# A change to a kernel

A Trainium2 kernel in raw Bass. Each change is traced through the code before it is run; then its result is given, and at the end why.

## The inputs

From the reference program:

~~~python
D_MODEL = 1024
BATCH = 1
SEQ = 128
DEPTH = 4
DEC_BATCH = 1
DEC_SEQ = 256
PAST_LEN = 128
GRID_W = 64
N_MIXERS = 3
N_ATTN_LAYERS = (DEPTH + 2) // 3
N_CONV_LAYERS = (DEPTH + 1) // 3
N_HGRN_LAYERS = DEPTH // 3
N_MOD = 9
N_NORMS = 6
D_FF = 2816
FFN_RES = 0.5
ATTN_HEADS = 16
ATTN_KV_HEADS = 4
ATTN_GROUPS = ATTN_HEADS // ATTN_KV_HEADS
HEAD_DIM = 64
ATTN_DIM = ATTN_HEADS * HEAD_DIM
WINDOW = 128
BLOCK = 128
ATTN_SCALE = HEAD_DIM ** -0.5
ROPE_BASE = 10000.0
ROPE_PAIRS_PER_AXIS = HEAD_DIM // 4
CONV_WIDTH = 3
HGRN_HEADS = 8
HGRN_DK = 128
HGRN_DV = D_MODEL // HGRN_HEADS
HGRN_FD = HGRN_HEADS * HGRN_DK
CHUNK = 16
EPS = 1e-6
kernel_name = 'hybrid_diffusion_prefix_trunk_step'
_drawn_inputs = setup_inputs
def setup_inputs(seed: int = 0) -> dict:
    key = jax.random.key(seed)
    ks = jax.random.split(key, 24)
    nrm = lambda k, shape, s: jax.random.normal(k, shape, jnp.float32) * s
    D = D_MODEL
    qkv_dim = ATTN_DIM + 2 * ATTN_KV_HEADS * HEAD_DIM
    return {
        'x_prompt': nrm(ks[0], (BATCH, SEQ, D), 1.0),
        'x_sample': nrm(ks[1], (DEC_BATCH, DEC_SEQ, D), 1.0),
        'cache_k': nrm(ks[2], (DEC_BATCH, N_ATTN_LAYERS, PAST_LEN, ATTN_KV_HEADS, HEAD_DIM), 1.0),
        'cache_v': nrm(ks[3], (DEC_BATCH, N_ATTN_LAYERS, PAST_LEN, ATTN_KV_HEADS, HEAD_DIM), 1.0),
        'state_hgrn': nrm(ks[4], (DEC_BATCH, N_HGRN_LAYERS, 2, HGRN_HEADS, HGRN_DK, HGRN_DV), 0.5),
        'c': nrm(ks[5], (DEC_BATCH, D), 1.0),
        'c_ctx': nrm(ks[6], (D,), 1.0),
        'w_ada': nrm(ks[7], (DEPTH, D, N_MOD * D), 0.5 * D ** -0.5),
        'b_ada': nrm(ks[8], (DEPTH, N_MOD * D), 0.01),
        'norm_g': 1.0 + nrm(ks[9], (DEPTH, N_NORMS, D), 0.05),
        'w_ffn_in': nrm(ks[10], (DEPTH, 2, D, 2 * D_FF), D ** -0.5),
        'w_ffn_out': nrm(ks[11], (DEPTH, 2, D_FF, D), D_FF ** -0.5),
        'w_attn_qkv': nrm(ks[12], (N_ATTN_LAYERS, D, qkv_dim), D ** -0.5),
        'w_attn_o': nrm(ks[13], (N_ATTN_LAYERS, ATTN_DIM, D), ATTN_DIM ** -0.5),
        'attn_sink': nrm(ks[14], (N_ATTN_LAYERS, ATTN_HEADS), 1.0),
        'w_conv_in': nrm(ks[15], (N_CONV_LAYERS, D, 3 * D), D ** -0.5),
        'conv_w': nrm(ks[16], (N_CONV_LAYERS, CONV_WIDTH, D), CONV_WIDTH ** -0.5),
        'conv_b': nrm(ks[17], (N_CONV_LAYERS, D), 0.01),
        'w_conv_out': nrm(ks[18], (N_CONV_LAYERS, D, D), D ** -0.5),
        'w_hgrn_in': nrm(ks[19], (N_HGRN_LAYERS, D, 3 * HGRN_FD + 2 * D), D ** -0.5),
        'hgrn_lb': nrm(ks[20], (2, DEPTH, HGRN_FD), 1.0),
        'hgrn_norm_g': 1.0 + nrm(ks[21], (N_HGRN_LAYERS, HGRN_DV), 0.05),
        'w_hgrn_out': nrm(ks[22], (N_HGRN_LAYERS, D, D), D ** -0.5),
    }
def setup_inputs(seed=0):
    import zlib
    import numpy as np
    out = dict(_drawn_inputs(seed))
    spreads = {}
    factors = {'state_hgrn': 8.0, 'attn_sink': 8.0, 'conv_b': 22.205, 'hgrn_norm_g': 17.066}
    for name, (base, spread) in spreads.items():
        noise = np.random.default_rng([zlib.crc32(name.encode()), seed]).standard_normal(out[name].shape)
        drawn = base * np.exp(spread * noise) if base else spread * noise
        out[name] = jnp.asarray(drawn.astype(out[name].dtype))
    for name, factor in factors.items():
        out[name] = (out[name] * factor).astype(out[name].dtype)
    return out
~~~

## The kernel

This version passes the check below. Parts that the changes do not touch are left out, as marked.

~~~python
from contextlib import ExitStack
import numpy as np
import concourse.bass as bass
from concourse import mybir
F32 = mybir.dt.float32
F32R = mybir.dt.float32r
I32 = mybir.dt.int32
ALU = mybir.AluOpType
ACT = mybir.ActivationFunctionType
AX_X = mybir.AxisListType.X
P = 128
D = 1024
DC = D // P
TP, TS = 128, 256
T = TP + TS
# ... lines 16 to 20 left out
HEADS, KVH, HD = 16, 4, 64
# ... lines 22 to 26 left out
HT = 11
SLOT = HT * P
ADA_COLS = 2 * P
LEVELS = 7
CREDIT = 4
# ... lines 32 to 37 stand in the diff
CORE_AT = 6
def host_constants():
    ident = np.eye(P, dtype=np.float32)
    sel = np.zeros((P, 8), np.float32)
    for q in range(4):
# ... lines 43 to 60 left out
        for kt in range(2):
# ... lines 62 to 80 left out
def build(nc, ins, outs, n_sub=12):
# ... lines 82 to 88 left out
    def at_a(f):
        return 0 if f == 0 else 3 * f - 1 if f <= FC - 3 else 56 + 2 * (f - FC + 3)
# ... lines 91 to 128 left out
    for s in range(N_SUB):
        mine, srcs = ffn_blocks(s) if sub_kind[s] == "ffn" else mixer_blocks(s)
        first_block.append(len(blocks))
        at = len(blocks)
        for ph in mine:
            ph.block0, ph.use0 = at, list(uses)
            at += 4 * ph.groups
            if ph.kind != "qkv":
                uses = [u + (ph.groups if ph.kind != "hgrn" else
                             sum(hgrn_bank(p) == j for p in range(4 * ph.groups))) for j, u in enumerate(uses)]
        in_blocks.append(at - len(blocks))
        use_end.append(list(uses))
        phases.append(mine)
        blocks += srcs
    first_block.append(len(blocks))
    def n_blocks(s):
        return first_block[s + 1] - first_block[s]
    def ffn_number(s):
        return sub_kind[:s].count("ffn")
# ... lines 148 to 175 stand in the diff
    def mod_cols(u):
        return slice(u * DC, (u + 1) * DC)
    def norm_col(s, post):
        return (s // 3 * N_NORMS + (s % 3) * 2 + post) * DC
    at = [16544]
    end_of_sbuf = 229344
    def place(name, shape, dt, offset=None):
        size = int(np.prod(shape[1:])) * 4
        size = (size + 31) // 32 * 32
        if offset is None:
            offset = at[0]
            at[0] += size
            assert at[0] <= end_of_sbuf, (name, at[0])
        return nc.alloc_sbuf_tensor_at(name, shape, dt, offset=offset)
# ... lines 190 to 203 left out
    h_end = at[0]
    raw = place("raw", [P, RAW, D], F32)
    w_hi = place("w_hi", [P, RING, D], F32R)
    w_lo = place("w_lo", [P, RING, D], F32R)
    x_at = at[0]
    at[0] += 67584
    x_end = at[0]
    o_hi = place("o_hi", [P, DC, T], F32R, x_at)
    o_lo = place("o_lo", [P, DC, T], F32R, x_at + 4 * DC * T)
    h2_hi = place("h2_hi", [P, H2, T], F32R, x_at)
    h2_lo = place("h2_lo", [P, H2, T], F32R, x_at + 4 * H2 * T)
    span = (x_at + 2 * 4 * DC * T, x_end)
    put = pool_of(span)
    og = put("og", [P, 2, D])
# ... lines 218 to 223 stand in the diff
    ada_raw = place("ada_raw", [P, DC // 2, D], F32)
    ring_end = at[0]
    g_rows = place("g_rows", [P, 2, D], F32)
    tmp = place("tmp", [P, 4, T], F32)
    junk = [tmp[:, :, :].rearrange("p a b -> p (a b)")[:, n * D // 2:(n + 1) * D // 2] for n in range(3)]
    ada_rows = place("ada_rows", [P, ADA_COLS], F32)
    base_k = place("base_k", [P, P + 40], F32)
    ident, sel, quad = base_k[:, 0:P], base_k[:, P:P + 8], base_k[:, P + 8:P + 40]
    ones = place("ones", [P, P], F32)
    mod = place("mod", [P, DEPTH * N_MOD * DC, 2], F32)
    b_cols = place("b_cols", [P, DEPTH * N_MOD * DC], F32)
    g_cols = place("g_cols", [P, DEPTH * N_NORMS * DC], F32)
    misc = place("misc", [P, 113], F32)
    CW, CB, CC, CX, LB, NG = 0, 24, 32, 40, 48, 112
    cond = place("cond", [P, DC, 32], F32)
    s_cols = place("s_cols", [P, DC, 2], F32)
    g_out = place("g_out", [P, 2, DC], F32)
    small = place("small", [P, 32], F32)
# ... lines 242 to 244 left out
    free_at = at[0]
    g_dram = nc.dram_tensor("g_dram", [N_SUB, 2, DC, P], F32, kind="Internal").ap()
    psum_stack = ExitStack()
    psum = [psum_stack.enter_context(nc.psum_tensor(f"bank{n}", [P, 512], F32)) for n in range(8)]
    sem_stack = ExitStack()
    def sem(name):
        return sem_stack.enter_context(nc.semaphore(name))
    raw_landed = [sem(f"raw_landed{n}") for n in range(RAW)]
    w_hi_made, w_lo_made, block_done = sem("w_hi_made"), sem("w_lo_made"), sem("block_done")
    bank_free = [sem(f"bank_free{n}") for n in range(4)]
# ... lines 255 to 261 stand in the diff
    g_written, g_landed = sem("g_written"), sem("g_landed")
    acc_done, squares_made, og_made, o_var_made, o_r_made = (
        sem("acc_done"), sem("squares_made"), sem("og_made"), sem("o_var_made"), sem("o_r_made"))
    h_lo_last, y_made, y_var_made, y_r_made, hn_made, hn_turned = (
        sem("h_lo_last"), sem("y_made"), sem("y_var_made"), sem("y_r_made"), sem("hn_made"), sem("hn_turned"))
    hf_low, hf_high = sem("hf_low"), sem("hf_high")
    h_low_made, h_high_made, h_lo_made = sem("h_low_made"), sem("h_high_made"), sem("h_lo_made")
    consts_in, consts_set = sem("consts_in"), sem("consts_set")
    vec_in, x_in = sem("vec_in"), sem("x_in")
    turn_done, turn_copied_v, turn_copied_a = sem("turn_done"), sem("turn_copied_v"), sem("turn_copied_a")
    cond_made = sem("cond_made")
    out_stored = sem("out_stored")
    def stores_until(s):
        return 2 * sub_kind[:s].count("attn")
    def need(eng, signal, n):
        if n > 0:
            eng.wait_ge(signal, n)
# ... lines 279 to 285 left out
    mix_hi_made, o_lo_made = sem("mix_hi_made"), sem("o_lo_made")
# ... lines 287 to 296 left out
    vt = put("vt", [P, NT, KVH * HD])
    pt2 = put("pt2", [P, KEYS])
    kc = put("kc", [P, KVH, P])
    vc = put("vc", [P, KVH * HD])
# ... lines 301 to 308 left out
    pt = [pt01[:, 0, :], pt01[:, 1, :], pt2[:, :]]
# ... lines 310 to 322 left out
    attn_in, attn_turned, attn_turn_copied = sem("attn_in"), sem("attn_turned"), sem("attn_turn_copied")
    rope_rot, k_dup_done, k_dup_copied = sem("rope_rot"), sem("k_dup_done"), sem("k_dup_copied")
    rope_cos, rope_sin, rope_add = sem("rope_cos"), sem("rope_sin"), sem("rope_add")
    sink8_made, score_done, score_read, neg_made = sem("sink8_made"), sem("score_done"), sem("score_read"), sem("neg_made")
    prob_made, soft_step, p_normed, pt_done = sem("prob_made"), sem("soft_step"), sem("p_normed"), sem("pt_done")
    pt_copied_v, pt_copied_a, pv_done = sem("pt_copied_v"), sem("pt_copied_a"), sem("pv_done")
    qkv_taken = sem("qkv_taken")
# ... lines 330 to 334 left out
    conv_step = sem("conv_step")
# ... lines 336 to 353 left out
    DECAYS = [2 * T - (2 * T >> lv) - T for lv in range(1, LEVELS + 2)]
# ... lines 355 to 357 left out
    SCORE, BYTOKEN, OUT = 2, 4, 6
# ... lines 359 to 372 left out
    def per_slot(name):
        return [sem(f"{name}{z}") for z in range(2)]
    mask_in, lb_step, sig_made = sem("mask_in"), sem("lb_step"), sem("sig_made")
# ... lines 376 to 388 left out
    def sp_core_start(sp, s):
        if sub_kind[s] == "attn":
            a = attn_number(s)
            sp.wait_ge(sums_made, sum_number[units_end[s - 1] - 1])
# ... lines 393 to 396 left out
            sp.dma_start(vc[:, :], W["cache_v"][0, a].rearrange("s g d -> s (g d)")).then_inc(attn_in, 16)
            sp.dma_start(sink[:, :], W["attn_sink"][a:a + 1, :].to_broadcast([P, HEADS])).then_inc(attn_in, 16)
        elif sub_kind[s] == "hgrn":
            sp_hgrn_start(sp, s)
    def sp_core(sp, s):
        if sub_kind[s] == "attn":
# ... lines 403 to 405 left out
            sp.dma_start(outs["new_v"][0, a].rearrange("s g d -> s (g d)"), vt[:, 0, :]).then_inc(out_stored, 16)
# ... lines 407 to 421 left out
    def pe_attn(pe, s, first_two, in_block, out_part):
        mm = nc.tensor.matmul
# ... lines 424 to 431 left out
        def turn_values():
            pe.wait_ge(qkv_taken, taken + 5)
            pe.wait_ge(k_dup_copied, KVH * (a + 1))
            for n in range(NT + 1):
                for c in range(2):
                    src = qkv[:, DC + 2 + c, n * P:(n + 1) * P] if n < NT else qkv[:, DC + c, 0:P]
                    at = 2 * (n % 2) + c
# ... lines 439 to 441 left out
        def dup(g):
# ... lines 443 to 446 left out
            else:
                pe.wait_ge(qkv_taken, taken + 2)
                pe.wait_ge(k_dup_copied, KVH * a + g - 1)
            mm(psum[4 + (g + 1) % 2][:, 0:T], dup_m[g % 2], qkv[:, DC + g // 2, :], start=True,
               stop=True).then_inc(k_dup_done, 1)
        def rotate(n):
# ... lines 453 to 460 left out
            mm(psum[rope_bank(n)][:, 0:TS], stat, qkv[:, src, TP:T], start=True, stop=True).then_inc(rope_rot, 1)
        def scores(j):
            g = 2 * j // (HEADS // KVH)
            pe.wait_ge(rope_add, ROPE * a + Q_AT[j] + 1)
            pe.wait_ge(k_dup_copied, KVH * a + g + 1)
            if j == 0:
                pe.wait_ge(qkv_taken, taken + 5)
            else:
                pe.wait_ge(score_read, HEADS * a + 2 * j)
# ... lines 470 to 475 left out
            for x, half in enumerate(halves):
                mm(psum[2 * x][:, TS:T], q[x][1], kc[half, g, :], start=True, stop=True)
            for x, half in enumerate(halves):
                mm(psum[2 * x + 1][:, TS:T], q[x][2], kc[half, g, :], start=True, stop=True)
            for x, half in enumerate(halves):
                mm(psum[2 * x][:, T:T + P], q[x][0], kd[half, g, 0:TP], start=True, stop=True).then_inc(score_done, 1)
        def turn_probs(h):
            n = HEADS * a + h
# ... lines 484 to 486 left out
            else:
                pe.wait_ge(pt_copied_v, n)
                pe.wait_ge(pt_copied_a, n)
            for k in range(KT_ALL):
# ... lines 491 to 519 stand in the diff
        dup(0)
        pe.wait_ge(qkv_taken, taken + 1)
        rotate(0)
        rotate(1)
        in_block(b0 + 3, qkv_bank(3))
# ... lines 525 to 532 left out
        scores(0)
        for j in range(DC - 1):
            pe.wait_ge(rope_sin, ROPE * a + FIRST_ROPES + j - (1 if j == 0 else 0))
            in_block(b0 + FIRST_ROPES + j, 7)
            if j == 0:
# ... lines 538 to 546 stand in the diff
        turn_probs(HEADS - 4)
        values(DC - 3)
        turn_probs(HEADS - 3)
        pe.wait_ge(score_read, HEADS * (a + 1))
        out_part(0, range(2))
        turn_probs(HEADS - 2)
        out_part(1, range(2))
        values(DC - 2)
        turn_probs(HEADS - 1)
        out_part(2, range(2))
        values(DC - 1)
        for c in range(DRAIN):
            out_part(c, range(2, NT))
    def act_attn(act, s, split):
        A = nc.scalar.activation
        a, mi, b0 = attn_number(s), mixer_number(s), first_block[s]
        def take(p):
            act.wait_ge(block_done, b0 + p + 1)
            A(qkv[:, QKV_CHUNKS[p], :], psum[qkv_bank(p)][:, 0:T], ACT.Copy).then_inc(qkv_taken, 1)
        def copy_cache():
            act.wait_ge(attn_turned, 3 * a + 1)
            A(kc[:, :, :].rearrange("p g s -> p (g s)"), psum[4][:, :], ACT.Copy).then_inc(attn_turn_copied, 1)
        def copy_values():
            act.wait_ge(attn_turned, 3 * a + 2)
            A(vt[:, 0:2, :].rearrange("p n d -> p (n d)"), psum[4][:, :], ACT.Copy).then_inc(attn_turn_copied, 1)
            act.wait_ge(attn_turned, 3 * a + 3)
            A(vt[:, 2, :], psum[5][:, 0:2 * P], ACT.Copy).then_inc(attn_turn_copied, 1)
            A(k_new[:, :], psum[5][:, 2 * P:4 * P], ACT.Copy).then_inc(attn_turn_copied, 1)
        def copy_key(g):
            act.wait_ge(k_dup_done, KVH * a + g + 1)
            A(kd[:, g, :], psum[4 + (g + 1) % 2][:, 0:T], ACT.Copy).then_inc(k_dup_copied, 1)
        def copy_probs(h):
            act.wait_ge(pt_done, HEADS * a + h + 1)
            if h >= 3:
                act.wait_ge(pv_done, DC * a + (h - 3) // 2 + 1)
            A(pt[h % 3][:, 0:512], psum[4][:, :], ACT.Copy).then_inc(pt_copied_a, 1)
            if h % 2 == 0:
                A(pt[h % 3][:, 512:KEYS], psum[5][:, 0:KEYS - 512], ACT.Copy).then_inc(pt_copied_v, 1)
        def probs(h):
            act.wait_ge(neg_made, HEADS * a + h + 1)
            if h >= 3:
                act.wait_ge(pt_done, HEADS * a + h - 2)
# ... lines 589 to 594 left out
        def output(c):
            act.wait_ge(pv_done, DC * a + c + 1)
            act.wait_ge(o_lo_made, DC * mi + c - 1 + CREDIT)
            A(tmp[:, 2 + c % 2, :], psum[6][:, 0:T], ACT.Copy)
            A(o_hi[:, c, :], psum[6][:, 0:T], ACT.Copy).then_inc(mix_hi_made, 1)
# ... lines 600 to 636 left out
    def dve_attn(dve, s, split):
        V = nc.vector
        a, b0 = attn_number(s), first_block[s]
        def rope(n):
            dve.wait_ge(rope_rot, ROPE * a + n + 1)
            V.tensor_tensor(rope_tmp[:, n % 2, :], psum[rope_bank(n)][:, 0:TS], sin_t, ALU.mult).then_inc(rope_sin, 1)
            dve.wait_ge(rope_cos, ROPE * a + n + 1)
            dve.wait_ge(rope_sin, ROPE * a + n + 1)
            V.tensor_tensor(rope_dst(n), rope_dst(n), rope_tmp[:, n % 2, :], ALU.add).then_inc(rope_add, 1)
        def maxima(h):
# ... lines 647 to 658 left out
            V.tensor_scalar(soft[:, x, 3:6], soft[:, x, 0:3], -SCALE, None, ALU.mult).then_inc(neg_made, 1)
        def copy_probs(h):
            dve.wait_ge(pt_done, HEADS * a + h + 1)
            if h >= 3:
                dve.wait_ge(pv_done, DC * a + (h - 3) // 2 + 1)
            V.tensor_copy(pt[h % 3][:, 512:KEYS], psum[5][:, 0:KEYS - 512]).then_inc(pt_copied_v, 1)
        def normalize(h):
            n, x = HEADS * a + h, h % 2
            dve.wait_ge(prob_made, n + 1)
            V.tensor_tensor(soft[:, x, 12:15], soft[:, x, 6:9], soft[:, x, 9:12], ALU.add).then_inc(soft_step, 1)
# ... lines 669 to 702 left out
    def gp_attn(gp, s):
        G = nc.gpsimd
        a, mi = attn_number(s), mixer_number(s)
        def cosine(n):
            kind, i = ROPE_ORDER[n]
            gp.wait_ge(rope_rot, ROPE * a + n + 1)
            if kind == "k":
                gp.wait_ge(k_dup_copied, KVH * a + i + 1)
# ... lines 711 to 725 left out
        A = nc.scalar.activation
# ... lines 727 to 733 left out
        V = nc.vector
# ... lines 735 to 803 left out
    def pe_hgrn(pe, s, first_two, in_block, out_part):
        mm = nc.tensor.matmul
# ... lines 806 to 865 left out
        def end_state(z, i):
            pe.wait_ge(kt_copied[z], i + 1)
            vt = values_of(2 * i + z)
# ... lines 869 to 872 left out
        def output(z, i):
# ... lines 874 to 877 left out
            out, vt, x, sc = psum[OUT + z], values_of(2 * i + z), far_scores(2 * i + z), hg_q[:, 2 * i + z, :]
# ... lines 879 to 946 left out
        A = nc.scalar.activation
        act.wait_ge(lb_step, 2)
        A(lb_exp[:, :, :, :], lb_exp[:, :, :, :], ACT.Exp).then_inc(lb_step, 1)
    def act_hgrn(act, s, split):
        A = nc.scalar.activation
# ... lines 952 to 964 left out
        def keys(z, i):
            need(act, kr_turned[z], i)
            for d in range(DIRS):
                evacuated(act, s, SLOTS * i + 2 + 2 * d + z)
                A(hg_kr[z][:, d, :], hg_f[d][:, 2 * i + z, :], ACT.Identity, bias=ones[:, 0:1],
                  scale=-1.0).then_inc(k_init[z], 1)
# ... lines 971 to 975 left out
        def values(z, i):
            act.wait_ge(v_turned[z], i + 1)
            A(hg_v[:, 2 * i + z, :], psum[BYTOKEN + z][:, 0:T], ACT.Copy).then_inc(vt_copied[z], 1)
# ... lines 979 to 1034 left out
    def dve_lower_bound(dve):
        V = nc.vector
        row = misc[:, LB:LB + DIRS * DEPTH * HG].rearrange("p (d l c) -> p d l c", d=DIRS, l=DEPTH)
        def cols(n):
# ... lines 1039 to 1054 left out
    def dve_hgrn(dve, s, split):
        V = nc.vector
        mi = mixer_number(s)
        ph = phases[s][0]
        def evacuate(p):
# ... lines 1060 to 1068 left out
            elif kind == "q":
                V.scalar_tensor_tensor(out=hg_q[:, h, :], in0=bank, scalar=P ** -0.5, in1=sig,
                                       op0=ALU.mult, op1=ALU.mult).then_inc(freed, 1)
            else:
                V.tensor_tensor(hg_g[:, h, :], bank, sig, ALU.mult).then_inc(freed, 1)
        def queries(z, i):
            need(dve, o_done[z], i)
            evacuated(dve, s, SLOTS * i + 4 + z)
            for d in range(DIRS):
                V.tensor_tensor(hg_qp[z][:, d, :], hg_q[:, 2 * i + z, :], hg_f[d][:, 2 * i + z, :],
                                ALU.mult).then_inc(q_step[z], 1)
        def level(z, i, lv):
# ... lines 1081 to 1085 left out
            for d in range(DIRS):
                part = halves(hg_qp[z][:, d, :], 1 << lv)[:, :, 1 - d]
                V.tensor_tensor(part, part, decay(z, d, h, lv, d), ALU.mult).then_inc(q_step[z], 1)
# ... lines 1089 to 1095 left out
        def far(z, i):
# ... lines 1097 to 1099 left out
            for d in range(DIRS):
                part = hg_qp[z][:, d, (2 - d) * P:(3 - d) * P]
                at = DECAYS[LEVELS - 1] + 1 + d
                V.tensor_scalar(part, part, hg_t[z][:, d, at:at + 1], None, ALU.mult).then_inc(q_step[z], 1)
        def gate(z, i):
# ... lines 1105 to 1108 left out
            V.scalar_tensor_tensor(out=tmp[:, 2 + z, :], in0=psum[OUT + z][:, 0:T], scalar=misc[:, NG:NG + 1],
                                   in1=hg_g[:, h, :], op0=ALU.mult, op1=ALU.mult).then_inc(o_gated[z], 1)
        def norm_variance(z, i):
            dve.wait_ge(o_var[z], i + 1)
            V.tensor_scalar(hg_r[z][:, 0:NT], psum[OUT + z][:, T:T + NT], 1.0 / P, EPS, ALU.mult,
                            ALU.add).then_inc(var_read[z], 1)
        def norm_diagonal(z, i):
            dve.wait_ge(root_made[z], i + 1)
            V.tensor_tensor(hg_v[:, 2 * i + z, :].rearrange("p (t q) -> p t q", t=NT),
                            ident.unsqueeze(1).to_broadcast([P, NT, P]),
                            hg_r[z][:, 4:4 + NT].unsqueeze(2).to_broadcast([P, NT, P]),
                            ALU.mult).then_inc(o_dg_made[z], 1)
        def norm_output(z, i):
            dve.wait_ge(o_spread[z], i + 1)
            dve.wait_ge(o_gated[z], i + 1)
            V.tensor_tensor(tmp[:, 2 + z, :], psum[OUT + z][:, 0:T], tmp[:, 2 + z, :], ALU.mult).then_inc(o_step[z], 1)
# ... lines 1125 to 1162 left out
    def gp_hgrn_core(gp, s):
# ... lines 1164 to 1166 left out
        def level(z, i, lv):
# ... lines 1168 to 1172 left out
            if lv == 0:
                for d in range(DIRS):
                    f = hg_f[d][:, h, :].rearrange("p (n two) -> p n two", two=2)
                    G.tensor_tensor(hg_t[z][:, d, 0:DECAYS[1]], f[:, :, 0], f[:, :, 1],
                                    ALU.mult).then_inc(t_step[z], 1)
            else:
                gp.wait_ge(t_step[z], T_STEPS * i + 1 + lv)
                t = hg_t[z][:, :, DECAYS[lv - 1]:DECAYS[lv]].rearrange("p d (n two) -> p d n two", two=2)
                G.tensor_tensor(hg_t[z][:, :, DECAYS[lv]:DECAYS[lv + 1]], t[:, :, :, 0], t[:, :, :, 1],
                                ALU.mult).then_inc(t_step[z], 1)
            for d in range(DIRS):
                part = halves(hg_kr[z][:, d, :], 1 << lv)[:, :, d]
                G.tensor_tensor(part, part, decay(z, d, h, lv, 1 - d), ALU.mult).then_inc(k_step[z], 1)
# ... lines 1186 to 1206 left out
    blk = block_ctx.__enter__()
# ... lines 1208 to 1220 left out
    @blk.sync
    def _(sp):
        def load_block(b):
            need(sp, w_lo_made, b - RAW + 1)
            src = blocks[b]
            dst = raw[:, b % RAW, :]
            if len(src.shape) == 3:
                dst = dst.rearrange("p (k n) -> p k n", n=P)
            sp.dma_start(dst, src).then_inc(raw_landed[b % RAW], 16)
        def load_ada(u, k):
            n = slab_number[u, k]
# ... lines 1232 to 1238 stand in the diff
            sp.dma_start(g_dram[s].rearrange("g c p -> p (g c)"), g_out[:, :, :].rearrange("p g c -> p (g c)"),
                         allow_slow_non_contiguous=True).then_inc(g_written, 16)
        def read_gains(s):
            sp.wait_ge(g_written, 16 * (s + 1))
            need(sp, og_made, 2 * NT * s)
            src = g_dram[s:s + 1].rearrange("s g c p -> s (g c p)").to_broadcast([P, 2 * D])
            sp.dma_start(g_rows[:, :, :].rearrange("p g d -> p (g d)"), src).then_inc(g_landed, 16)
        def sub_layer(s):
            b0 = first_block[s]
            slabs = {}
            if sub_kind[s] == "ffn":
                for f in range(FC):
                    for n, slab in enumerate(slabs_at(s, f)):
                        slabs.setdefault(at_a(f) + 3 + n, []).append(slab)
            for b in range(n_blocks(s)):
                if s > 0 or b >= 4:
                    load_block(b0 + b)
                for u, k in slabs.get(b, ()):
                    if s > 0 and sub_kind[s - 1] == "attn":
                        sp.wait_ge(pv_done, DC * (attn_number(s - 1) + 1))
                    load_ada(u, k)
# ... lines 1260 to 1270 left out
            if sub_kind[s] == "attn":
                sp_core(sp, s)
                sp.wait_ge(prob_made, HEADS * (attn_number(s) + 1))
                sp.wait_ge(pt_done, HEADS * attn_number(s) + HEADS - 1)
# ... lines 1275 to 1303 left out
    def _(pe):
        mm = nc.tensor.matmul
# ... lines 1306 to 1361 left out
        def out_block(s, c, b, tiles=range(NT)):
            pe.wait_ge(w_lo_made, b + 1)
            out_ready(s, c)
            hi, lo = moving_out(s, c)
# ... lines 1366 to 1377 left out
        def out_tail(s, chunks, b):
# ... lines 1379 to 1381 left out
            for t in range(NT):
                for n, i in late_last if t == 0 else order:
# ... lines 1384 to 1386 left out
                    hi, lo = moving_out(s, chunks[i])
# ... lines 1388 to 1404 left out
        def ada_half(half, bank, slab):
            for n in range(DC // 2):
                k = (half % 2) * (DC // 2) + n
                for q in range(4):
                    last = mm(psum[bank][32 * q:32 * q + 32, 0:ADA_COLS], cond[:, k, :],
                              slab(n)[:, q * ADA_COLS:(q + 1) * ADA_COLS], start=(n == 0), stop=(n == DC // 2 - 1),
                              tile_position=(0, 32 * q))
            last.then_inc(ada_used, 1)
        def fold_columns(u, bank):
            pe.wait_ge(sums_made, sum_number[u])
# ... lines 1415 to 1426 left out
        def slab_landed(half):
            def slab(n):
                number = slab_number[half // 2, half % 2 * (DC // 2) + n]
                pe.wait_ge(ada_landed[number % (DC // 2)], 16 * (number // (DC // 2) + 1))
                return ada_raw[:, number % (DC // 2), :]
            return slab
        def ffn(s):
            b0, n0 = first_block[s], FC * ffn_number(s)
            folds = folds_of(s)
            for f in range(FC):
# ... lines 1437 to 1448 left out
                if f in folds and f < FC - 1:
                    pe.wait_ge(mods_made, folds[f] + 1)
# ... lines 1451 to 1490 left out
        for half in range(4):
# ... lines 1492 to 1495 left out
            def slab(n, half=half):
                pe.wait_ge(ada_first_in[4 * half + n], 16)
                return ada_first[4 * half + n]
            ada_half(half, 6, slab)
# ... lines 1500 to 1505 stand in the diff
            if sub_kind[s] == "ffn":
                ffn(s)
            else:
                mixer(s)
    @blk.scalar
    def _(act):
        A = nc.scalar.activation
        def split(b):
            if b >= len(blocks):
                return
# ... lines 1516 to 1521 stand in the diff
            need(act, ada_turned, u)
            A(ada_rows[:, :], psum[bank][:, 0:ADA_COLS], ACT.Copy).then_inc(rows_copied, 1)
        def ffn(s):
            b0, n0 = first_block[s], FC * ffn_number(s)
            split_to = 6
            for f in range(FC):
                for b in range(split_to, at_a(f) + 6):
                    split(b0 + b)
                split_to = max(split_to, at_a(f) + 6)
                act.wait_ge(block_done, b0 + at_a(f) + 1)
                need(act, b_read, n0 + f - 1)
# ... lines 1533 to 1538 stand in the diff
            b0, n_in = first_block[s], in_blocks[s]
            if sub_kind[s] == "attn":
                load_table(ACT.Exp)
                act_attn(act, s, split)
            for ph in phases[s]:
                if ph.kind == "hgrn":
                    act_hgrn(act, s, split)
# ... lines 1546 to 1587 left out
        def boundary(e):
# ... lines 1589 to 1607 left out
                modulate(e, 1, 1)
                modulate(e, 2, 1)
                modulate(e, 2, 0)
            else:
                for t in range(NT):
# ... lines 1613 to 1620 stand in the diff
                modulate(e, 2, 1)
                modulate(e, 2, 0)
            if e < N_SUB:
                for b in range(2, 6):
                    split(first_block[e] + b)
        def turn_copy(n, dst, src):
            act.wait_ge(turn_done, n + 1)
            A(dst, src, ACT.Copy).then_inc(turn_copied_a, 1)
        bias_rows = W["b_ada"].rearrange("l (r p) -> (l r) p", p=P)
        gain_rows = W["norm_g"].rearrange("l n (r p) -> (l n r) p", p=P)
        for n, (src, r0, nr) in enumerate(((bias_rows, 0, 128), (bias_rows, 128, 128), (bias_rows, 256, 32),
# ... lines 1632 to 1637 left out
        A(cond[:, :, 0], misc[:, CX:CX + DC], ACT.Silu).then_inc(cond_made, 1)
        A(cond[:, :, 1], misc[:, CC:CC + DC], ACT.Silu).then_inc(cond_made, 1)
# ... lines 1640 to 1646 left out
    @blk.vector
    def _(dve):
        V = nc.vector
        def split(b):
            if b >= len(blocks):
                return
# ... lines 1653 to 1658 stand in the diff
            dve.wait_ge(rows_copied, u + 1)
            V.tensor_tensor(ada_rows[:, :], psum[bank][:, 0:ADA_COLS], ada_rows[:, :], ALU.add).then_inc(rows_made, 1)
# ... lines 1661 to 1681 stand in the diff
            V.tensor_tensor(mod[:, mod_cols(u), :], psum[bank][:, at:at + 2 * DC].rearrange("p (c g) -> p c g", g=2),
# ... lines 1683 to 1689 stand in the diff
                    for b in range(split_to, at_a(f) + 7):
                        split(b0 + b)
                    split_to = max(split_to, at_a(f) + 7)
                dve.wait_ge(a_read, n0 + f + 1)
                dve.wait_ge(block_done, b0 + at_b(f) + 1)
                need(dve, h2_lo_made, n0 + f - 1)
                V.tensor_tensor(tmp[:, 2 + f % 2, :], psum[7][:, 0:T], tmp[:, f % 2, :], ALU.mult).then_inc(b_read, 1)
                dve.wait_ge(b_read, n0 + f + 1)
                if f >= H2:
                    dve.wait_ge(block_done, b0 + at_o(f - H2) + 1)
# ... lines 1700 to 1709 stand in the diff
            b0, n_in = first_block[s], in_blocks[s]
            for ph in phases[s]:
                if ph.kind == "hgrn":
                    dve_hgrn(dve, s, split)
                elif ph.kind == "qkv":
                    dve_attn(dve, s, split)
                if ph.kind in ("hgrn", "qkv"):
                    continue
                for i in range(ph.groups):
                    for half in range(2):
                        dve_mix(dve, ph, i, half)
                        p = ph.block0 - b0 + 4 * i + 2 * half
                        split(b0 + p + 6)
# ... lines 1723 to 1725 left out
        def variance(ss, var, t, made):
            V.tensor_scalar(var[:, t:t + 1], ss[:, 2 * t:2 * t + 1], EPS, ss[:, 2 * t + 1:2 * t + 2], ALU.add,
                            ALU.add).then_inc(made, 1)
        def gated(e, t, n):
# ... lines 1730 to 1732 left out
            V.tensor_tensor(og[:, t % 2, columns(n)], psum[2 * t + n][:, :], g_rows[:, group_of(t), columns(n)],
                            ALU.mult).then_inc(og_made, 1)
# ... lines 1735 to 1737 left out
        def residual(e, t):
            dve.wait_ge(og_made, 2 * (NT * (e - 1) + t) + 2)
            dve.wait_ge(o_r_made, NT * (e - 1) + t + 1)
            for n in range(2):
                V.scalar_tensor_tensor(out=y[:, t, columns(n)], in0=og[:, t % 2, columns(n)],
                                       scalar=o_r[:, t:t + 1], in1=y[:, t, columns(n)], op0=ALU.mult,
                                       op1=ALU.add).then_inc(y_made, 1)
# ... lines 1745 to 1747 left out
        def normed(e, t):
# ... lines 1749 to 1751 left out
            for n in range(2):
                V.tensor_scalar(hn[:, t % 2, columns(n)], y[:, t, columns(n)], y_r[:, t:t + 1], None,
                                ALU.mult).then_inc(hn_made, 1)
# ... lines 1755 to 1769 left out
        def lo_last(e, half):
            t, ks = NT - 1, slice(4 * half, 4 * half + 4)
# ... lines 1772 to 1775 left out
        def boundary(e):
            if e == 0:
                for t in range(NT):
                    y_variance(e, t)
                for t in range(NT):
                    normed(e, t)
# ... lines 1782 to 1789 stand in the diff
                hi_last(e, 0)
                hi_last(e, 1)
                lo_last(e, 1)
                lo_last(e, 0)
# ... lines 1794 to 1832 left out
        V.memset(cond[:, :, :], 0.0).then_inc(cond_made, 1)
        V.memset(ones[:, :], 1.0).then_inc(consts_set, 1)
        V.memset(m_half, -0.5).then_inc(consts_set, 1)
# ... lines 1836 to 1849 left out
    def _(gp):
        G = nc.gpsimd
        cols_n = [0]
        def scale_gains(s):
# ... lines 1854 to 1858 left out
            G.tensor_tensor(s_cols[:, :, :], mod[:, mod_cols(3 * s + 1), :], g, ALU.mult).then_inc(cols_step, 1)
            gp.wait_ge(cols_step, n)
            G.tensor_tensor(s_cols[:, :, :], s_cols[:, :, :], g, ALU.add).then_inc(s_ready, 1)
        def out_gains(s):
# ... lines 1863 to 1866 left out
            if s % 3 == 1:
                G.tensor_tensor(g_out[:, :, :], m, g, ALU.mult).then_inc(g_ready, 1)
                return
            n = cols_n[0] = cols_n[0] + 1
            G.tensor_tensor(g_out[:, :, :], m, g, ALU.mult).then_inc(cols_step, 1)
            gp.wait_ge(cols_step, n)
            G.tensor_scalar(g_out[:, :, :], g_out[:, :, :], 0.5, None, ALU.mult).then_inc(g_ready, 1)
# ... lines 1874 to 1931 left out
        gp.wait_ge(consts_set, 2)
# ... lines 1933 to 1959 left out
~~~

## The check

Each version is built for the chip and then run in the instruction-level simulator with its race detector on. The run must end, and the outputs must be finite and agree with the reference within bounds. A version can fail by a data race, a semaphore race, a deadlock, NaN or inf, wrong values, a read of memory that it has not written, or a refusal by the build. The simulator fills memory that was never written with NaN and refuses most reads of bytes that still belong to an earlier tile.

## Change 1, to the kernel above

~~~diff
--- before.py
+++ after.py
@@ -32,6 +32,7 @@
 RAW, RING, H2 = 4, 6, 4
 TAIL = 4
 DRAIN = 3
+UNREAD = 20
 HGRN_KINDS = ("q", "ff", "fb", "v", "g")
 HGRN_COLUMNS = ("q", "v", "ff", "fb", "g")
 SLOTS = 2 * len(HGRN_KINDS)
@@ -148,28 +149,28 @@
     units_of = {0: (2, 8), 1: (8, 8), 2: (8, 13), 3: (13, 17), 4: (17, 17), 5: (17, 22), 6: (22, 26), 7: (26, 26),
                 8: (26, 31), 9: (31, 36), 10: (36, 36), 11: (36, 36)}
     units_end = [units_of[s][1] for s in range(12)]
-    FOLD_F = 4
-    SIX = (4, 3, 3, 3, 4, 3)
-    def unit_steps(s):
+    FOLD_F, SPREAD_F = 4, 20
+    def slab_steps(s):
         u0, u1 = units_of[s]
-        steps = SIX if u1 - u0 == len(SIX) else (FOLD_F,) * (u1 - u0)
-        return [(u0 + i, sum(steps[:i]), n) for i, n in enumerate(steps)]
-    def sums_of(s):
-        return {f0 + n: u for u, f0, n in unit_steps(s)}
+        steps = {}
+        for i in range((u1 - u0) * (DC - 1)):
+            n, k = divmod(i, DC - 1)
+            f = i * SPREAD_F // ((u1 - u0) * (DC - 1)) if (u1 - u0) * FOLD_F > SPREAD_F else FOLD_F * n + k // 2
+            if k == 0:
+                steps.setdefault(f, []).append((u0 + n, 0))
+            steps.setdefault(f, []).append((u0 + n, k + 1))
+        return steps
+    def slabs_at(s, f):
+        return slab_steps(s).get(f, [])
     def folds_of(s):
-        return {f + 1: u for f, u in sums_of(s).items()}
-    def slabs_at(s, f):
-        for u, f0, n in unit_steps(s):
-            if f0 <= f < f0 + n:
-                each = -(-DC // n)
-                return [(u, k) for k in range((f - f0) * each, min(DC, (f - f0 + 1) * each))]
-        return []
-    slab_number, fold_number, sum_number = {}, {}, {}
+        return {f + 1: u for f, slabs in slab_steps(s).items() for u, k in slabs if k == DC - 1}
+    slab_number, fold_number, sum_number, slab_order = {}, {}, {}, []
     for s in range(N_SUB):
         for u in range(*units_of[s]):
             for k in range(DC):
-                slab_number[u, k] = len(slab_number)
-                fold_number[u, k] = 2 * len(slab_number)
+                slab_number[u, k] = len(slab_order)
+                slab_order.append((u, k))
+                fold_number[u, k] = 2 * ((DC - 1) * len(sum_number) + k)
             sum_number[u] = len(sum_number) + 1
     def ada_src(u, k):
         return W["w_ada"][u // N_MOD, k * P:(k + 1) * P, (u % N_MOD) * D:(u % N_MOD + 1) * D]
@@ -218,6 +219,7 @@
     hn = put("hn", [P, 2, D])
     hf = put("hf", [P, NT, DC, P])
     fold = place("fold", [P, 2, D], F32, x_end - 2 * D * 4)
+    fold = [fold, place("fold_odd", [P, 2, D], F32, x_at + 4 * 2 * H2 * T)]
     fold_sums = place("fold_sums", [P, 2, D // 32], F32, x_end - 2 * D * 4 - 2 * D // 32 * 4)
     span_rest = (span[0] + 7 * D * 4, x_end)
     ring_at = at[0]
@@ -255,7 +257,7 @@
     a_read, b_read, h2_hi_made, h2_lo_made = sem("a_read"), sem("b_read"), sem("h2_hi_made"), sem("h2_lo_made")
     ada_landed = [sem(f"ada_landed{n}") for n in range(DC // 2)]
     ada_first_in = [sem(f"ada_first_in{n}") for n in range(2 * DC)]
-    fold_made, sums_made = sem("fold_made"), sem("sums_made")
+    fold_begun, fold_made, sums_made = sem("fold_begun"), sem("fold_made"), sem("sums_made")
     ada_used, rows_copied, rows_made = sem("ada_used"), sem("rows_copied"), sem("rows_made")
     ada_turned, mods_made = sem("ada_turned"), sem("mods_made")
     s_ready, g_ready, cols_step = sem("s_ready"), sem("g_ready"), sem("cols_step")
@@ -491,29 +493,35 @@
                 last = nc.tensor.transpose(psum[4 + k // 4][:, k % 4 * P:(k % 4 + 1) * P],
                                            pr[h % 3][:, k * P:(k + 1) * P], ident)
             last.then_inc(pt_done, 1)
-        def values(c):
-            g = 2 * c // (HEADS // KVH)
+        def values_ready(c):
             pe.wait_ge(pt_copied_v, HEADS * a + 2 * c + 2)
             pe.wait_ge(pt_copied_a, HEADS * a + 2 * c + 2)
             if c == 0:
                 pe.wait_ge(rope_sin, ROPE * a + FIRST_ROPES)
             else:
                 pe.wait_ge(mix_hi_made, DC * mi + c)
-            cols = slice(g * HD, (g + 1) * HD)
-            key = [vt[:, 1, cols], vt[:, 2, cols], vc[:, cols]]
+        def context_values(c):
+            cols = slice(2 * c // (HEADS // KVH) * HD, (2 * c // (HEADS // KVH) + 1) * HD)
             for x in range(2):
                 lo = HD * x
                 mm(psum[6][lo:lo + HD, 0:P], vt[:, 0, cols], pt[(2 * c + x) % 3][:, 3 * P:4 * P], start=True,
                    stop=True, tile_position=(0, lo))
-            for blk in range(2):
-                for k in range(3):
-                    kt = 4 * blk + k
-                    for x in range(2):
-                        lo = HD * x
-                        last = mm(psum[6][lo:lo + HD, (1 + blk) * P:(2 + blk) * P], key[k],
-                                  pt[(2 * c + x) % 3][:, kt * P:(kt + 1) * P], start=(k == 0), stop=(k == 2),
-                                  tile_position=(0, lo))
-            last.then_inc(pv_done, 1)
+        def sample_values(c, blk):
+            cols = slice(2 * c // (HEADS // KVH) * HD, (2 * c // (HEADS // KVH) + 1) * HD)
+            for k, key in enumerate((vt[:, 1, cols], vt[:, 2, cols], vc[:, cols])):
+                kt = 4 * blk + k
+                for x in range(2):
+                    lo = HD * x
+                    last = mm(psum[6][lo:lo + HD, (1 + blk) * P:(2 + blk) * P], key,
+                              pt[(2 * c + x) % 3][:, kt * P:(kt + 1) * P], start=(k == 0), stop=(k == 2),
+                              tile_position=(0, lo))
+            if blk == 1:
+                last.then_inc(pv_done, 1)
+        def values(c):
+            values_ready(c)
+            context_values(c)
+            sample_values(c, 0)
+            sample_values(c, 1)
         first_two(s, (0, 1))
         in_block(b0 + 2, qkv_bank(2))
         turn_cache()
@@ -538,9 +546,13 @@
                 turn_values()
             else:
                 turn_probs(2 * j - 2)
+            if j >= 2:
+                values_ready(j - 2)
+                context_values(j - 2)
+                sample_values(j - 2, 0)
             rotate(FIRST_ROPES + j)
             if j >= 2:
-                values(j - 2)
+                sample_values(j - 2, 1)
             if j >= 1:
                 turn_probs(2 * j - 1)
             scores(j + 1)
@@ -1232,7 +1244,11 @@
             if n < DC // 2:
                 sp.wait_ge(ada_used, 1)
             else:
-                sp.wait_ge(fold_made, 2 * (n - DC // 2 + 1))
+                u_held, k_held = slab_order[n - DC // 2]
+                if k_held == 0:
+                    sp.wait_ge(fold_begun, 2 * sum_number[u_held])
+                else:
+                    sp.wait_ge(fold_made, fold_number[u_held, k_held])
             sp.dma_start(ada_raw[:, n % (DC // 2), :], ada_src(u, k)).then_inc(ada_landed[n % (DC // 2)], 16)
         def write_gains(s):
             sp.wait_ge(g_ready, s + 1)
@@ -1500,6 +1516,9 @@
             if half % 2 == 1:
                 need(pe, mods_made, half // 2)
                 ada_turn(half // 2, 7)
+        pe.wait_ge(consts_set, 1)
+        for _ in range(UNREAD):
+            mm(psum[6][:, 0:P], ident, ones[:, :], start=True, stop=True)
         pe.wait_ge(mods_made, 2)
         first_tile(0)
         for s in range(N_SUB):
@@ -1516,6 +1535,13 @@
             act.wait_ge(raw_landed[b % RAW], 16 * (b // RAW + 1))
             need(act, block_done, b - RING + 1)
             A(w_hi[:, b % RING, :], raw[:, b % RAW, :], ACT.Copy).then_inc(w_hi_made, 1)
+        def fold_first(u):
+            n = slab_number[u, 0]
+            act.wait_ge(ada_landed[n % (DC // 2)], 16 * (n // (DC // 2) + 1))
+            need(act, sums_made, sum_number[u] - 2)
+            for g in range(2):
+                A(fold[u % 2][:, g, :], ada_raw[:, n % (DC // 2), :], ACT.Copy,
+                  scale=cond[:, 0, g:g + 1]).then_inc(fold_begun, 1)
         def ada_copy(half, bank):
             u = half // 2
             act.wait_ge(ada_used, 2 * u + 1)
@@ -1533,6 +1559,9 @@
                 A(tmp[:, f % 2, :], psum[6][:, 0:T], ACT.Silu).then_inc(a_read, 1)
                 split(b0 + split_to)
                 split_to += 1
+                for u, k in slabs_at(s, f):
+                    if k == 0:
+                        fold_first(u)
             for b in range(split_to, n_blocks(s) + 2):
                 split(b0 + b)
         def mixer(s):
@@ -1613,8 +1642,6 @@
                     y_squares(e, t)
                 ada_copy(0, 6)
                 ada_copy(2, 6)
-                split(0)
-                split(1)
                 for t in range(NT - 1):
                     modulate(e, t, 0)
                     modulate(e, t, 1)
@@ -1653,6 +1680,9 @@
             dve.wait_ge(w_hi_made, b + 1)
             V.tensor_tensor(w_lo[:, b % RING, :], raw[:, b % RAW, :], w_hi[:, b % RING, :].bitcast(F32),
                             ALU.subtract).then_inc(w_lo_made, 1)
+        def round_first(b):
+            dve.wait_ge(raw_landed[b % RAW], 16 * (b // RAW + 1))
+            V.tensor_copy(w_hi[:, b % RING, :], raw[:, b % RAW, :]).then_inc(w_hi_made, 1)
         def ada_add(half, bank):
             u = half // 2
             dve.wait_ge(ada_used, 2 * u + 2)
@@ -1661,21 +1691,19 @@
         def fold_slab(u, k):
             n = slab_number[u, k]
             dve.wait_ge(ada_landed[n % (DC // 2)], 16 * (n // (DC // 2) + 1))
-            if k == 0:
-                need(dve, sums_made, sum_number[u] - 1)
             for g in range(2):
-                slab, c, acc = ada_raw[:, n % (DC // 2), :], cond[:, k, g:g + 1], fold[:, g, :]
-                if k == 0:
-                    V.tensor_scalar(acc, slab, c, None, ALU.mult).then_inc(fold_made, 1)
+                acc = fold[u % 2][:, g, :]
+                if k == 1:
+                    dve.wait_ge(fold_begun, 2 * sum_number[u] - 1 + g)
                 else:
                     dve.wait_ge(fold_made, fold_number[u, k] - 3 + g)
-                    V.scalar_tensor_tensor(out=acc, in0=slab, scalar=c, in1=acc, op0=ALU.mult,
-                                           op1=ALU.add).then_inc(fold_made, 1)
+                V.scalar_tensor_tensor(out=acc, in0=ada_raw[:, n % (DC // 2), :], scalar=cond[:, k, g:g + 1], in1=acc,
+                                       op0=ALU.mult, op1=ALU.add).then_inc(fold_made, 1)
         def fold_sum(u):
             dve.wait_ge(fold_made, fold_number[u, DC - 1])
             need(dve, ada_turned, u)
-            V.tensor_reduce(fold_sums[:, :, :], fold[:, :, :].rearrange("p g (b i) -> p g b i", i=32), AX_X, ALU.add,
-                            apply_transpose=True).then_inc(sums_made, 1)
+            V.tensor_reduce(fold_sums[:, :, :], fold[u % 2][:, :, :].rearrange("p g (b i) -> p g b i", i=32), AX_X,
+                            ALU.add, apply_transpose=True).then_inc(sums_made, 1)
         def mod_add(u, bank, at=0):
             dve.wait_ge(ada_turned, u + 1)
             bias = b_cols[:, mod_cols(u)].unsqueeze(2).to_broadcast([P, DC, 2])
@@ -1683,7 +1711,7 @@
                             bias, ALU.add).then_inc(mods_made, 1)
         def ffn(s):
             b0, n0 = first_block[s], FC * ffn_number(s)
-            sums, folds = sums_of(s), folds_of(s)
+            folds = folds_of(s)
             split_to = 6
             for f in range(FC):
                 if f > 0:
@@ -1700,10 +1728,11 @@
                 V.tensor_copy(h2_hi[:, f % H2, :], tmp[:, 2 + f % 2, :]).then_inc(h2_hi_made, 1)
                 if f in folds:
                     mod_add(folds[f], 6, T)
-                if f in sums:
-                    fold_sum(sums[f])
                 for u, k in slabs_at(s, f):
-                    fold_slab(u, k)
+                    if k > 0:
+                        fold_slab(u, k)
+                    if k == DC - 1:
+                        fold_sum(u)
             for b in range(split_to, n_blocks(s) + 2):
                 split(b0 + b)
         def mixer(s):
@@ -1782,8 +1811,9 @@
                 for u in range(2):
                     ada_add(2 * u + 1, 6)
                     mod_add(u, 7)
-                for u in range(2):
-                    split(u)
+                for b in range(2):
+                    round_first(b)
+                    split(b)
                 for t in range(NT - 1):
                     hi_of(e, t, 0)
                     hi_of(e, t, 1)
~~~

### Trace

1. Hunks, in order.
   - `UNREAD = 20`: a constant.
   - `slab_steps`, `slabs_at`, `folds_of`: a new schedule of ada slabs over FFN steps f, plus `slab_order` and a smaller `fold_number`.
   - `fold` becomes two buffers; `fold_odd` sits at `x_at + 4 * 2 * H2 * T`.
   - New semaphore `fold_begun`.
   - `values` in attention is split into four parts around `rotate` (banks 6 and 7).
   - `load_ada` on SP: the slot-reuse wait becomes `fold_begun` for k = 0 and `fold_made` otherwise.
   - PE: 20 unread matmuls into bank 6.
   - ACT: `fold_first`, called at the end of an FFN step; `split(0)`, `split(1)` are removed from boundary 0.
   - DVE: `round_first`, `fold_slab` from k = 1, `fold_sum` reading `fold[u % 2]`, and `fold_sum` called after the slab with k = 7.

2. The schedule, first trip. Sub-layer 0 has `units_of[0] = (2, 8)`, six units, and 6 * 4 = 24 > 20, so `f = i * 20 // 42`. i = 0, 1, 2 give 0, 0, 0 (40 // 42 = 0); i = 3, 4 give 60 // 42 = 1 and 80 // 42 = 1; i = 5 gives 2. At k = 0 two slabs are appended. So f = 0 holds (2,0), (2,1), (2,2), (2,3), and f = 1 holds (2,4), (2,5). Last trip: i = 41 gives 820 // 42 = 19. The closing k = 7 slabs fall at f = 2, 6, 9, 12, 16, 19, so folds are at 3, 7, 10, 13, 17, 20, all below FC - 1 = 21. The fold part closes.

3. `fold_number` against the increments. Each unit now makes 14 increments of `fold_made` (k = 1 to 7, two groups). For the first unit k = 1 gives 2 and k = 7 gives 14. `fold_slab` at k = 2 waits 4 - 3 + g = 1 + g, the matching group of k = 1. At k = 1 it waits `2 * sum_number[u] - 1 + g`, the matching ACT write. `fold_sum` waits 14. These close.

4. `fold_odd` placement. H2 = 4 and T = 384, so it covers x_at + 12288 to x_at + 20480. The two h2 buffers end at 12288. `o_hi` is 4 * 8 * 384 = 12288 bytes, so `fold_odd` overlies `o_lo`, which the printed names tie to the mixers. Is it still being read when a mixer writes `o_lo`? The last `mod_add` waits `ada_turned`, which PE raises after waiting `sums_made`, so DVE is past the read before the boundary. For an FFN after a mixer, `fold_first` follows a wait on `block_done` of the new sub-layer, and the Trainium skill's TensorE page says matmuls complete in program order, so the older `o_lo` reads are over. `need(act, sums_made, sum_number[u] - 2)` protects reuse two units later. No fault seen.

5. Attention split. `sample_values(j - 2, 1)` now follows `rotate`, still on bank 6, and `pv_done` still rides the last matmul. The accumulation groups for block 0 and block 1 remain whole: `start` at k = 0 and stop at k = 2, with block 0's group complete before block 1 opens. `rotate` between them goes to `rope_bank(n)`, whose definition is left out; no group is open at that point. The readiness waits move ahead of `rotate`: `pt_copied_v` and `pt_copied_a` for c = j - 2 come from heads 2j - 4 and 2j - 3, transposed in the earlier iteration. No cycle is visible here.

6. The unread matmuls. `ones` is covered by `consts_set` if its first increment is DVE's memset, which is first in the printed order. Bank 6 was read by `ada_add(3, 6)`; `ada_turn(1, 7)` comes before the new loop, but its wait is left out, so this ordering is not settled by a printed line. Operands are plain SBUF fp32 to PSUM, 128 columns, within a bank.

7. `round_first`. DVE now raises `w_hi_made` for blocks 0 and 1, and ACT raises it for blocks 2 to 5 after its modulates. Could ACT's increment for block 2 meet DVE's `wait_ge(w_hi_made, 1)`? ACT's modulates depend on DVE's `mod_add`, which precedes `round_first`, but `modulate` is left out, so whether something later than `round_first` is also awaited cannot be told. This is a possible semaphore race, unproved.

8. SP placement of slabs. `slabs.setdefault(at_a(f) + 3 + n, [])` with at_a(0) = 0 puts f = 0's four slabs at b = 3, 4, 5, 6. at_a(1) = 3 - 1 = 2, so f = 1's slabs go at b = 5, 6. The lists are b = 5: [(2,2), (2,4)] and b = 6: [(2,3), (2,5)]. SP therefore issues slab number 4 before slab number 3. Does the early slab 4 have its slot? n = 4 uses slot 0, and `slab_order[0] = (2, 0)`, so `k_held == 0` and SP executes `sp.wait_ge(fold_begun, 2 * sum_number[u_held])`, that is fold_begun >= 2, inside iteration b = 5.

9. Who supplies it? Only `fold_first(2)` on ACT. ACT's `ffn(0)` starts with `split_to = 6`; at f = 0 `range(6, at_a(0) + 6)` is empty. It waits `block_done` for block 0, runs the Silu, then `split(b0 + split_to)`, which is `split(6)`, and only afterwards the loop calling `fold_first`. `split(6)` starts with `act.wait_ge(raw_landed[2], 32)`: 16 from block 2 and 16 from block 6.

10. Who loads block 6? SP does, by `load_block(b0 + b)` at b = 6, after the b = 5 slab list. SP is held at b = 5 on `fold_begun >= 2`, ACT is held on block 6, and block 6 waits for SP. Could block 6 come from an earlier load? The guard `if s > 0 or b >= 4` leaves only blocks 0 to 3 to be loaded ahead, and block 6 would reuse the slot of block 2, so no. The cycle closes on every schedule.

11. Check against five units: f = 0 gives slabs k = 0 to 2 at b = 3, 4, 5 and f = 1 gives k = 3, 4 at b = 5, 6. There the first reuse wait is at b = 6, after `load_block(6)` was issued, so ACT can finish `split` and begin the fold. Only the six-unit sub-layer 0 is caught, and it runs first.

12. Weighing. The SP to ACT cycle in the first FFN is certain from printed lines: SP waits for `fold_begun`, ACT waits for `raw_landed[2] >= 32`. The shared `w_hi_made` is earlier in time but only possible, since `modulate` is unseen. The forecast is a hang in the first FFN sub-layer.

Verdict before the run: it deadlocks (chance of passing: 4 in 100).

### Result

The version deadlocked.

~~~text
DeadlockException: Deadlock detected!
simulate(): machine quiescent with 19 timeline(s) still parked — deadlock:
  core 0 I-180: parked on SemWait { wait: SyncWait { sync_type: semaphore, id: 135, ant_name: Some("fold_begun"), wait_mode: sem_ge_imm, wait_value: Some(2), wait_reg: None }, receive_overhead_ns: 0 }
  core 0 I-22134: parked on SemWait { wait: SyncWait { sync_type: semaphore, id: 102, ant_name: Some("raw_landed2"), wait_mode: sem_ge_imm, wait_value: Some(32), wait_reg: None }, receive_overhead_ns: 4 }
  core 0 I-2564: parked on SemWait { wait: SyncWait { sync_type: semaphore, id: 111, ant_name: Some("a_read"), wait_mode: sem_ge_imm, wait_value: Some(2), wait_reg: None }, receive_overhead_ns: 12 }
  core 0 I-26425: parked on SemWait { wait: SyncWait { sync_type: semaphore, id: 135, ant_name: Some("fold_begun"), wait_mode: sem_ge_imm, wait_value: Some(1), wait_reg: None }, receive_overhead_ns: 7 }
  core 0 I-32635: parked on SemWait { wait: SyncWait { sync_type: semaphore, id: 113, ant_name: Some("h2_hi_made"), wait_mode: sem_ge_imm, wait_value: Some(2), wait_reg: None }, receive_overhead_ns: 35 }
[cut]
~~~

## Trying a fix

Steps 8 to 10 found this: SP is parked on `fold_begun` 2, ACT on `raw_landed2` 32, and DVE waits for `fold_begun` 1 behind them. ACT must copy the landed k = 0 slab before `split(6)`, which keeps the slab schedule and its slot guard.

~~~diff
--- before.py
+++ after.py
@@ -1558,9 +1558,9 @@
                 need(act, b_read, n0 + f - 1)
                 A(tmp[:, f % 2, :], psum[6][:, 0:T], ACT.Silu).then_inc(a_read, 1)
-                split(b0 + split_to)
-                split_to += 1
                 for u, k in slabs_at(s, f):
                     if k == 0:
                         fold_first(u)
+                split(b0 + split_to)
+                split_to += 1
             for b in range(split_to, n_blocks(s) + 2):
                 split(b0 + b)
~~~

`fold_first(2)` now needs only slab 0, issued at b = 3, so `fold_begun` reaches 2 before ACT asks for block 6. For later units the k = 0 slab lies at most three blocks past `at_a(f) + 3`, and the raw slots up to there need only splits already made. The unseen order between DVE's `round_first` and ACT's first `w_hi_made` increments remains the main risk, with the moved attention waits behind it. Chance of passing: 66 in 100.

The patched version passed the check.

The run confirms that with `fold_first` ahead of `split(b0 + split_to)` the program ends and its outputs agree; the patched version was not run on a chip. The patch cures the cycle and keeps the change's schedule. At a k = 0 step, ACT's next block split now comes after the wait for the slab. SP still issues slab 4 ahead of slab 3 and block 6; the placement in `sub_layer` is another place to mend.

## Why change 1 failed

The rule comes from the code: what an in-order queue waits for must not depend on a load further down that same queue. Before the change, `SIX` put two slabs at each of f = 0 and 1, so slab 4 fell at f = 2, b = 5 + 3 = 8, after block 6. A chip would likely hang too (not run): the Trainium skill's page on debugging hangs lists unsatisfiable semaphore waits as a cause.

The trace in hindsight. Steps 8 to 10 decided it, and they hold. Step 11 is false in "There the first reuse wait is at b = 6": five-unit sub-layers start at s = 2, where the first slab is number 6 * 8 = 48, so SP already waits at b = 3, on slab 44 from sub-layer 0. At b = 6 comes the first wait on a slab of the same sub-layer, and `load_block` there does precede it, so the conclusion stands. Steps 5, 6 and 7 lean on left-out lines (`rope_bank`, `ada_turn`, `modulate`). The doubt of step 7 about `w_hi_made` concerns lines that the patched version leaves as they were, and the simulator accepted them; for the chip that settles nothing.

To carry over. When a prefetch schedule is made denser, list the issuing queue's order by block and check that each slot-reuse wait comes after every load that the releasing engine needs before its release.
